# A change to a kernel

A Trainium2 kernel in Tile. Each change is traced through the code before it is run; then its result is given, and at the end why.

## The inputs

From the reference program:

~~~python
D_MODEL = 1024
BATCH = 1
SEQ = 256
DEPTH = 2
N_HEADS = 16
HEAD_DIM = D_MODEL // N_HEADS
Q_BLOCK = 128
MOBA_BLOCK = 256
MOBA_TOPK = 3
N_BUCKETS = 32
MAX_DISTANCE = 128
D_FF = 2816
N_EXPERTS = 8
TOP_K = 2
D_FF_EXPERT = 3584
N_DENSE = (DEPTH + 1) // 2
N_MOE = DEPTH // 2
RMS_EPS = 1e-6
NEG_BIG = -1e30
kernel_name = 'hybrid_stickbreak_moba_moe_block'
_drawn_inputs = setup_inputs
def setup_inputs(seed: int = 0) -> dict:
    key = jax.random.key(seed)
    ks = jax.random.split(key, 14)
    nrm = lambda k, shape, fan_in: jax.random.normal(k, shape, jnp.float32) * fan_in ** -0.5
    x = jax.random.normal(ks[0], (BATCH, SEQ, D_MODEL), jnp.float32)
    w_qkv = nrm(ks[1], (DEPTH, D_MODEL, 3 * D_MODEL), D_MODEL)
    w_o = nrm(ks[2], (DEPTH, D_MODEL, D_MODEL), D_MODEL)
    mixer_norm = 1.0 + 0.02 * jax.random.normal(ks[3], (DEPTH, D_MODEL), jnp.float32)
    ffn_norm = 1.0 + 0.02 * jax.random.normal(ks[4], (DEPTH, D_MODEL), jnp.float32)
    rel_bias = 0.5 * jax.random.normal(ks[5], (N_BUCKETS, N_HEADS), jnp.float32)
    w1 = nrm(ks[6], (N_DENSE, D_MODEL, D_FF), D_MODEL)
    w3 = nrm(ks[7], (N_DENSE, D_MODEL, D_FF), D_MODEL)
    w2 = nrm(ks[8], (N_DENSE, D_FF, D_MODEL), D_FF)
    router = nrm(ks[9], (N_MOE, D_MODEL, N_EXPERTS), D_MODEL)
    e_w1 = nrm(ks[10], (N_MOE, N_EXPERTS, D_MODEL, D_FF_EXPERT), D_MODEL)
    e_w3 = nrm(ks[11], (N_MOE, N_EXPERTS, D_MODEL, D_FF_EXPERT), D_MODEL)
    e_w2 = nrm(ks[12], (N_MOE, N_EXPERTS, D_FF_EXPERT, D_MODEL), D_FF_EXPERT)
    final_norm = 1.0 + 0.02 * jax.random.normal(ks[13], (D_MODEL,), jnp.float32)
    return {'x': x, 'w_qkv': w_qkv, 'w_o': w_o, 'mixer_norm': mixer_norm,
            'ffn_norm': ffn_norm, 'rel_bias': rel_bias, 'w1': w1, 'w3': w3, 'w2': w2,
            'router': router, 'e_w1': e_w1, 'e_w3': e_w3, 'e_w2': e_w2,
            'final_norm': final_norm}
def setup_inputs(seed=0):
    import zlib
    import numpy as np
    out = dict(_drawn_inputs(seed))
    spreads = {}
    factors = {}
    for name, (base, spread) in spreads.items():
        noise = np.random.default_rng([zlib.crc32(name.encode()), seed]).standard_normal(out[name].shape)
        drawn = base * np.exp(spread * noise) if base else spread * noise
        out[name] = __import__('jax').numpy.asarray(drawn.astype(out[name].dtype))
    for name, factor in factors.items():
        out[name] = (out[name] * factor).astype(out[name].dtype)
    return out
~~~

## The kernel

This version passes the check below. Parts that the changes do not touch are left out, as marked.

~~~python
# ... lines 1 to 3 stand in the diff
import concourse.tile as tile
from concourse import mybir
from concourse.bass import ds
from concourse._compat import with_exitstack
F32 = mybir.dt.float32
F32R = mybir.dt.float32r
BF16 = mybir.dt.bfloat16
AF = mybir.ActivationFunctionType
ALU = mybir.AluOpType
PSUM = bass.MemoryType.PSUM
P = 128
D = 1024
S = 256
NB = S // P
NC = D // P
NH = 16
DH = 64
DFF = 2816
NE = 8
DFE = 3584
FC = 512
EPS = 1e-6
BIG = 1e30
# ... lines 27 to 36 stand in the diff
    nc = tc.nc
    nc.scalar.preload_act_table_set("natural_log_exp_and_others")
    const = ctx.enter_context(tc.tile_pool(name="const", bufs=1))
    ring = ctx.enter_context(tc.tile_pool(name="ring", bufs=RING))
    split = ctx.enter_context(tc.tile_pool(name="split", bufs=4))
    act = ctx.enter_context(tc.tile_pool(name="act", bufs=1))
    small = ctx.enter_context(tc.tile_pool(name="small", bufs=2))
    psp = ctx.enter_context(tc.tile_pool(name="psp", bufs=1, space=PSUM))
    dramp = ctx.enter_context(tc.tile_pool(name="dramp", bufs=1, space=bass.MemoryType.DRAM))
    bank = [psp.tile([P, FC], F32, name=f"bank{i}") for i in range(8)]
    jobs = []
    def cols(w, f0, fn, nk=4):
        v = w.rearrange("(c p) f -> p c f", p=P)
        for c in range(0, NC, nk):
            jobs.append((v[:, c:c + nk, f0:f0 + fn], nk, fn))
    def rows(w, f0, fn):
        v = w[f0:f0 + fn].rearrange("(p j) d -> p j d", p=P)
        for j in range(0, fn // P, 2):
            jobs.append((v[:, j:j + 2], 2, D))
    def orows(w, r0, n=FC):
        v = w[r0:r0 + n].rearrange("(c p) d -> p c d", p=P)
        for j in range(0, n // P, 2):
            jobs.append((v[:, j:j + 2], 2, D))
    fcs = [(0, DFF % FC)] + [(f, FC) for f in range(DFF % FC, DFF, FC)]
    ecs = [(f, min(FC, DFE - f)) for f in range(0, DFE, FC)]
    for layer in range(2):
# ... lines 63 to 65 left out
        for g in range(2):
            orows(w_o[layer], g * 512)
        if layer == 0:
            for i, (f0, fn) in enumerate(fcs):
                cols(w1[0], f0, fn, 4 if fn == FC else 8)
                cols(w3[0], f0, fn, 4 if fn == FC else 8)
# ... lines 72 to 75 left out
    for e in range(NE):
        for f0, fn in ecs:
            cols(e_w1[0, e], f0, fn)
            cols(e_w3[0, e], f0, fn)
            if prev is not None:
                rows(e_w2[0, prev[0]], prev[1], prev[2])
            prev = (e, f0, fn)
    tail = e_w2[0, prev[0]][prev[1]:].rearrange("(p j) d -> p j d", p=P)
    jobs.append((tail[:, :, :FC], 4, FC))
    jobs.append((tail[:, :2, FC:], 2, FC))
    jobs.append((tail[:, 2:, FC:], 2, FC))
    def behind(*pairs):
        for a, b in pairs:
            if b is not None:
                tc.add_manual_dep(a.ins, b.ins.name,
# ... lines 91 to 117 stand in the diff
            k = min(nk, HALF // fn)
            for c0 in range(0, nk, k):
                wh = split.tile([P, HALF], F32R, name="wh")
                wl = split.tile([P, HALF], F32R, name="wl")
                m = k * fn
                src = t[:, c0 * fn:c0 * fn + m]
                if g is None:
                    i0 = nc.scalar.activation(wh[:, :m], src, AF.Copy)
                    i1 = nc.vector.tensor_sub(wl[:, :m], src, wh[:, :m].bitcast(F32))
                    if taken >= free:
                        behind((i0, hold[0]), (i1, hold[1]))
                else:
                    for c in range(k):
                        cs = slice(c * fn, (c + 1) * fn)
                        gc = gcol[:, g, got + c0 + c:got + c0 + c + 1]
                        i0 = nc.scalar.activation(wh[:, cs], src[:, cs], AF.Copy, scale=gc)
                        i1 = nc.vector.scalar_tensor_tensor(
                            wl[:, cs], src[:, cs], gc, wh[:, cs].bitcast(F32), op0=ALU.mult,
# ... lines 136 to 141 stand in the diff
            got += nk
        assert got == n
    def mm3(ps, s, m, start, stop):
        i0 = nc.tensor.matmul(ps, s[0], m[0], start=start, stop=False)
        nc.tensor.matmul(ps, s[0], m[1], start=False, stop=False)
        i1 = nc.tensor.matmul(ps, s[1], m[0], start=False, stop=stop)
        return i0, i1
    def split_out(src, h, l):
# ... lines 150 to 174 stand in the diff
                            pattern=[[1, P]], channel_multiplier=-1)
    iota = const.tile([P, P], BF16, name="iota")
    nc.gpsimd.iota(iota, pattern=[[1, P]], base=1, channel_multiplier=0,
                   allow_small_or_imprecise_dtypes=True)
    before = const.tile([P, NE, NE], BF16, name="before")
    nc.gpsimd.memset(before, 1.0)
    nc.gpsimd.affine_select(out=before, in_=before, compare_op=ALU.is_gt, fill=0.0, base=0,
                            pattern=[[1, NE], [-1, NE]], channel_multiplier=0)
    rv_d = dramp.tile([NH, P, NV], F32, name="rv_d")
    rb = op0.tile([N_BUCKETS, NH], F32, name="rb", bufs=1)
# ... lines 185 to 194 stand in the diff
                      ap=[[NV - 1, P], [P * NV, n], [1, S]])
# ... lines 196 to 225 stand in the diff
    def rms_row(pool, n, ps):
        for b in range(NB):
            nc.tensor.matmul(ps[:, b * P:(b + 1) * P], rms[n][b].to_broadcast([P, P]), ident,
                             start=b == 0, stop=b == NB - 1, skip_group_check=True)
        t = pool.tile([P, S], F32, name="rms_row", bufs=1)
        nc.scalar.activation(t, ps[:, :S], AF.Copy)
        return t
    def turned(ps, c, w):
        for m in range(4):
            to = ps[m // 2].rearrange("p (m b t) -> p m b t", b=NB, t=P)[:, m % 2]
            ms = slice(m * P, (m + 1) * P)
            for i, (a, z) in enumerate(((0, x_h), (0, x_l), (1, x_h))):
                nc.tensor.matmul(to, w[a][:, ms], z[:, :, c], start=c + i + m % 2 == 0,
                                 stop=c == NC - 1 and m % 2 == 1 and i == 2,
# ... lines 240 to 247 stand in the diff
        acc = [[bank[0], bank[1]], [bank[2], bank[7]]]
        qT, kT, vv = {}, {}, {}
        if not layer:
            identb = wp.tile([P, P], BF16, name="identb", bufs=1)
            nc.vector.tensor_copy(identb, ident)
            maskb = wp.tile([P, P], BF16, name="maskb", bufs=1)
# ... lines 254 to 256 left out
            tri = wp.tile([P, P], F32, name="tri", bufs=1)
            nc.gpsimd.memset(tri, -1.0)
            nc.gpsimd.affine_select(out=tri, in_=tri, compare_op=ALU.is_ge, fill=0.0, base=0,
                                    pattern=[[-1, P]], channel_multiplier=1)
            ntri = wp.tile([P, P], F32R, name="ntri", bufs=1)
            nc.vector.tensor_copy(ntri, tri)
            nones = wp.tile([P, P], F32R, name="nones", bufs=1)
# ... lines 264 to 273 stand in the diff
                for c, w in enumerate(stream(NC, layer)):
                    yield from turned(ps, c, w)
                for i in range(2):
                    nc.vector.scalar_tensor_tensor(
                        t[:, 2 * i:2 * i + 2], ps[i].rearrange("p (m t) -> p m t", t=S),
                        qs if part == 0 else 1.0,
                        row.unsqueeze(1).to_broadcast([P, 2, S]), op0=ALU.mult, op1=ALU.mult)
# ... lines 281 to 286 stand in the diff
            else:
                for c, w in enumerate(stream(NC, layer)):
                    for b in range(NB):
                        mm3(ps[b], xs(b, c), w, c == 0, c == NC - 1)
                        yield
            if part == 2:
                nc.scalar.activation(t[:, 0], ps[0], AF.Copy, scale=rs[0])
                nc.vector.tensor_scalar(t[:, 1], ps[1], rs[1], None, op0=ALU.mult)
                return
            nat = [op.tile([P, FC], F32, name="nat") for _ in range(NB)]
            nc.scalar.activation(nat[0], ps[0], AF.Copy, scale=rs[0])
            nc.vector.tensor_scalar(nat[1], ps[1], rs[1], None, op0=ALU.mult)
            for b in range(NB):
                for i in range(4):
                    nc.tensor.transpose(bank[2][:, i * P:(i + 1) * P],
                                        nat[b][:, i * P:(i + 1) * P], ident)
                nc.vector.tensor_scalar(t[:, :, b * P:(b + 1) * P],
                                        bank[2].rearrange("p (i t) -> p i t", t=P), qs, None,
                                        op0=ALU.mult)
        rot = [0]
        def next_bank(n):
            if not layer:
# ... lines 309 to 327 left out
        def stick(n):
# ... lines 329 to 332 left out
            nc.tensor.matmul(z[:, S:], k[:, P:], q[:, P:], start=False, stop=False,
                             skip_group_check=True)
            nc.tensor.matmul(z[:, :P], identb, maskb, start=False, stop=False,
                             skip_group_check=True)
            nc.tensor.matmul(z[:, S:], identb, maskb, start=False, stop=True,
                             skip_group_check=True)
# ... lines 339 to 348 left out
            for i, s in enumerate((sl, sh)):
                nc.tensor.matmul(z, ntri, s, start=False, stop=False, skip_group_check=True)
                nc.tensor.matmul(z[:, P:S], nones, s[:, S:], start=False, stop=i == 1,
                                 skip_group_check=True)
# ... lines 353 to 356 left out
        def soft(n):
# ... lines 358 to 361 left out
            nc.tensor.matmul(z[:, :P], q[:, :P], k[:, :P], start=True, stop=False,
                             skip_group_check=True)
# ... lines 364 to 368 left out
            halves = ((slice(0, P), slice(P, S)), (slice(P, 3 * P), slice(0, S)))
# ... lines 370 to 379 left out
            pt = next_bank(n)[:, :3 * P]
# ... lines 381 to 386 left out
        def w_out(g):
            def part(b, i, w):
                pr = g * 4 + i
                first = None
                for half in range(2):
                    i0, i1 = mm3(acc[b][half],
                        (oh_t[:, pr, b * P:(b + 1) * P], ol_t[:, pr, b * P:(b + 1) * P]),
                        tuple(a[:, half * FC:(half + 1) * FC] for a in w), pr == 0, pr == NC - 1)
                    first = first or i0
                return first, i1
            if g == 0:
                for i, w in enumerate(stream(4)):
                    for b in range(NB):
                        part(b, i, w)
# ... lines 401 to 403 left out
            for i in range(2):
                w = next(ws)
                for b in range(NB):
                    part(b, i, w)
                    yield
            ws = list(ws)
            for b in range(NB):
                for i in range(2):
                    first, final = part(b, i + 2, ws[i])
                if b:
                    behind((first, b0_last))
                b0_last = final
                for half in range(2):
                    hs = slice(half * FC, (half + 1) * FC)
                    nc.vector.tensor_add(ht[b][:, hs], ht[b][:, hs], acc[b][half])
                then(b)
        def chain(*gens):
            for x in gens:
                yield from x()
# ... lines 423 to 429 stand in the diff
        fill1 = w_out(0)
        fill2 = w_out(1)
        def pump(f, n):
            for _ in range(n):
                next(f, None)
        head = soft if layer else stick
        running = {}
# ... lines 437 to 442 stand in the diff
                next(running[s])
            pump(f, n // 2)
            if 0 <= s - 2 < NH:
                next(running[s - 2])
            pump(f, n - n // 2)
            if 0 <= s - 3 < NH:
                next(running.pop(s - 3), None)
        pools.close()
        mid()
        for _ in fill2:
            pass
    def gate_mul(t, p1, p3, n, rs=None):
# ... lines 455 to 457 left out
        else:
            nc.scalar.activation(t[:, :n], p1[:, :n], AF.Silu, scale=rs)
            nc.vector.scalar_tensor_tensor(t[:, :n], p3[:, :n], rs, t[:, :n], op0=ALU.mult,
                                           op1=ALU.mult)
        return t
    def hid_t(t, n, ps, a, c, apart=True):
        k = n // P
        tv = t[:, :n].rearrange("p (f j) -> p j f" if apart else "p (j f) -> p j f", j=k)
        for j in range(k):
            nc.tensor.transpose(ps[:, j * P:(j + 1) * P], tv[:, j], ident)
        split_out(ps[:, :n], a[:, :n], c[:, :n])
        return [(a[:, j * P:(j + 1) * P], c[:, j * P:(j + 1) * P]) for j in range(k)]
    def down(ps, hT, j, w, start, stop):
        for half in range(2):
            mm3(ps[half], hT[j], tuple(a[:, half * FC:(half + 1) * FC] for a in w),
                start and j == 0, stop and j == len(hT) - 1)
    def dense_ffn(pool, hold, then):
        y = [[bank[0], bank[1]], [bank[2], bank[7]]]
        pend = None
        last = len(fcs) - 1
        for i, (f0, n) in enumerate(fcs):
            if i == 0:
# ... lines 480 to 487 left out
                hT = [hid_t(hid[b], n, y[b][0], pool.tile([P, FC], F32R, name="hth"),
                            pool.tile([P, FC], F32R, name="htl"), False) for b in range(NB)]
            else:
# ... lines 491 to 495 left out
                hT = [[], []]
                for m in range(2):
                    u = [pool.tile([P, FC], F32, name="hid") for _ in range(2)]
                    for k in range(2):
                        nc.vector.tensor_mul(u[k].rearrange("p (m t) -> p m t", t=S),
                                             bank[3 + 2 * k + m].rearrange("p (m t) -> p m t", t=S),
# ... lines 502 to 505 left out
                    split_out(u[1], a, z)
                    for j in range(2):
                        for b in range(NB):
                            ts = slice(j * S + b * P, j * S + (b + 1) * P)
                            hT[b].append((a[:, ts], z[:, ts]))
            if pend is not None:
                for j, w in enumerate(stream(len(pend[0]))):
                    for b in range(NB):
                        down(y[b], pend[b], j, w, i == 1, False)
            pend = hT
        ws = list(stream(len(pend[0])))
        for b in range(NB):
            for j, w in enumerate(ws):
                down(y[b], pend[b], j, w, False, True)
            for half in range(2):
# ... lines 521 to 530 stand in the diff
    layer0.close()
    with tc.tile_pool(name="fp", bufs=4) as fp:
        dense_ffn(fp, hold, lambda b: hold.append(norm_t(b, 1)))
    mp = ctx.enter_context(tc.tile_pool(name="mp", bufs=1))
    rt = mp.tile([P, NC, NE], F32, name="rt")
    nc.gpsimd.dma_start(rt, router[0].rearrange("(c p) e -> p c e", p=P))
    nc.vector.tensor_mul(rt, rt, gcol[:, 3].unsqueeze(2).to_broadcast([P, NC, NE]))
    lg = mp.tile([P, NB, NE], F32, name="lg")
# ... lines 539 to 558 stand in the diff
        eq = mp.tile([P, NE, NE], BF16, name="eq")
        nc.vector.tensor_tensor(eq, oth, own, op=ALU.is_equal)
        nc.vector.tensor_mul(eq, eq, before)
# ... lines 562 to 582 stand in the diff
            nc.gpsimd.dma_start(t, src.partition_broadcast(P))
            gains.append(t)
    tiles = {}
    def bias(pool, n):
# ... lines 587 to 607 stand in the diff
    ex = mp.tile([P, 3, NB], F32, name="ex")
    gate = mp.tile([P, NB, NE], F32, name="gate")
    def gates():
        for i in range(2):
            behind((nc.vector.tensor_scalar(isk[:, i], rank, float(i), None, op0=ALU.is_equal),
                    held[1]))
            for b in range(NB):
                nc.vector.scalar_tensor_tensor(top[:, i, b], lg[:, b], rms[3][b], isk[:, i, b],
                                               op0=ALU.mult, op1=ALU.mult)
# ... lines 617 to 619 left out
        nc.vector.tensor_scalar(ex[:, 1], ex[:, 0], 1.0, None, op0=ALU.add)
        nc.vector.reciprocal(ex[:, 1], ex[:, 1])
        nc.vector.tensor_mul(ex[:, 2], ex[:, 0], ex[:, 1])
        for b in range(NB):
            nc.vector.tensor_scalar(gate[:, b], isk[:, 0, b], ex[:, 1, b:b + 1], None,
# ... lines 625 to 655 stand in the diff
        for b in range(NB):
            nc.tensor.matmul(ps[:, S:S + 1], pe[:, b].bitcast(F32), gate[:, b, e:e + 1],
# ... lines 658 to 664 stand in the diff
        nc.scalar.activation(yh, y[half], AF.Copy, scale=gs)
# ... lines 666 to 672 stand in the diff
            yh, yl = split_y(half, gs, out)
            for b in range(NB):
                ps = bank[7] if n % 2 else bank[2]
                n += 1
                nc.tensor.matmul(ps, pt[:, b], yl, start=True, stop=False)
                i0 = nc.tensor.matmul(ps, pt[:, b], yh, start=False, stop=True)
# ... lines 679 to 692 stand in the diff
            for bk in (b1, b3):
                if bk == b3:
                    held[:] = None, None
# ... lines 696 to 702 stand in the diff
                    down(y, hT, j, w, pend[0] == 0, pend[0] == len(ecs) - 1)
# ... lines 704 to 710 stand in the diff
                    for b in range(NB):
                        nc.tensor.matmul(cps[:, :NE], ones, sel[:, b], start=b == 0,
                                         stop=b == NB - 1)
                    most = mp.tile([P, 1], F32, name="most")
                    nc.vector.tensor_reduce(most, cps[:, :NE], axis=mybir.AxisListType.X,
                                            op=ALU.max)
# ... lines 717 to 730 stand in the diff
        nc.sync.dma_start(row[half][:1],
                          final_norm[half * FC:(half + 1) * FC].unsqueeze(0))
    most_v = nc.values_load(most_i[0:1, 0:1], min_val=0, max_val=S)
    def rest(e):
        gs = ep.tile([P, 1], F32, name="gs")
        scr = ring.tile([P, GRAN], F32, name="raw")
        scr2 = ring.tile([P, GRAN], F32, name="raw")
        pe = scr2[:, D + S:D + 2 * S].rearrange("p (b t) -> p b t", t=P)
        xe = scr2[:, :D].rearrange("p (c t) -> p c t", t=P)
        pt = scr2[:, D:D + S].rearrange("p (b t) -> p b t", t=P)
        for b in range(NB):
            nc.vector.tensor_scalar(pe[:, b], iota, pos2[:, b, ds(e, 1)], None, op0=ALU.is_equal)
        for b in range(NB):
            nc.tensor.transpose(bank[2][:, b * P:(b + 1) * P], pe[:, b], ident)
        nc.vector.tensor_copy(pt.rearrange("p b t -> p (b t)"), bank[2][:, :S])
        ge = ep.tile([P, NB], F32, name="ge")
# ... lines 747 to 750 left out
        nc.vector.tensor_copy(gs, bank[7][:, :1])
        for i in range(2):
            for c in range(4):
                cc = 4 * i + c
                for b in range(NB):
                    nc.tensor.matmul(bank[3 + i][:, c * P:(c + 1) * P],
                                     hn[b][:, cc * P:(cc + 1) * P], pe[:, b],
                                     start=b == 0 and c == 0, stop=b == NB - 1 and c == 3,
                                     skip_group_check=True)
            nc.vector.tensor_copy(xe[:, 4 * i:4 * i + 4].rearrange("p c t -> p (c t)"),
                                  bank[3 + i])
        for i, (f0, n) in enumerate(ecs):
# ... lines 763 to 765 left out
                    t = ring.tile([P, GRAN], F32, name="raw")
# ... lines 767 to 772 left out
            hT = scr[:, D:D + FC]
            hv = hid.rearrange("p (f j) -> p j f", j=4)
            for j in range(4):
                nc.tensor.transpose(bank[2][:, j * P:(j + 1) * P], hv[:, j], ident)
            nc.vector.tensor_copy(hT, bank[2])
            wv = e_w2[0][ds(e, 1), f0:f0 + n].rearrange("o (p j) d -> p (o j) d", p=P)
            for j in range(0, 4, 2):
                t = ring.tile([P, GRAN], F32, name="raw")
                tv = t.rearrange("p (c f) -> p c f", f=D)
                nc.sync.dma_start(tv, wv[:, j:j + 2])
                for k in range(2):
                    for half in range(2):
                        nc.tensor.matmul(bank[5 + half], hT[:, (j + k) * P:(j + k + 1) * P],
                                         tv[:, k, half * FC:(half + 1) * FC],
                                         start=i == 0 and j + k == 0,
                                         stop=i == len(ecs) - 1 and j + k == 3)
        yf = scr[:, :D]
        for half in range(2):
            hs = slice(half * FC, (half + 1) * FC)
            nc.vector.tensor_scalar(yf[:, hs], bank[5 + half], gs, None, op0=ALU.mult)
            for b in range(NB):
                nc.tensor.matmul(bank[3 + b], pt[:, b], yf[:, hs], start=True, stop=True)
                nc.vector.tensor_add(ht[b][:, hs], ht[b][:, hs], bank[3 + b])
    with tc.If(most_v > P):
        with tc.For_i(0, NE) as e:
            rest(e)
    ss = small.tile([P, NB, 2], F32, name="ss2")
    for half in range(2):
# ... lines 801 to 807 stand in the diff
                                 accum_out=ss[:, b, half:half + 1])
    for b in range(NB):
        behind((nc.vector.tensor_mul(ht[b][:, :FC], ht[b][:, :FC], bank[3]), i1))
        ms = small.tile([P, 1], F32, name="ms")
        nc.vector.tensor_scalar(ms, ss[:, b, 0:1], 1.0 / D, EPS, op0=ALU.mult, op1=ALU.add)
        i1 = nc.vector.scalar_tensor_tensor(ms, ss[:, b, 1:2], 1.0 / D, ms, op0=ALU.mult,
# ... lines 814 to 816 left out
        nc.scalar.activation(hn[b][:, :FC], ht[b][:, :FC], AF.Copy, scale=rs)
        nc.sync.dma_start(out[0, b * P:(b + 1) * P, :FC], hn[b][:, :FC])
        nc.vector.scalar_tensor_tensor(hn[b][:, FC:], ht[b][:, FC:], rs, bank[4],
                                       op0=ALU.mult, op1=ALU.mult)
        nc.sync.dma_start(out[0, b * P:(b + 1) * P, FC:], hn[b][:, FC:])
_INS = ['x', 'w_qkv', 'w_o', 'mixer_norm', 'ffn_norm', 'rel_bias', 'w1', 'w3', 'w2', 'router',
        'e_w1', 'e_w3', 'e_w2', 'final_norm']
_OUTS = [((1, S, D), 'float32')]
def _bucket_onehot():
    import numpy as np
    dist = np.arange(S - 1, -1, -1)
# ... lines 828 to 833 left out
def kernel(**inputs):
# ... lines 835 to 842 left out
    for name, a in given:
        arrays[f"in_{name}_dram"] = a
        args.append(nc.dram_tensor(f"in_{name}_dram", a.shape, _mybir.dt.from_np(a.dtype), kind="ExternalInput").ap())
    for i, (shape, dtype) in enumerate(_OUTS):
        dt = _mybir.dt.from_np(_np.dtype(dtype))
        args.append(nc.dram_tensor(f"out_{i}_dram", shape, dt, kind="ExternalOutput").ap())
# ... lines 849 to 853 left out
~~~

## The check

Each version is built for the chip and then run in the instruction-level simulator with its race detector on. The run must end, and the outputs must be finite and agree with the reference within bounds. A version can fail by a data race, a semaphore race, a deadlock, NaN or inf, wrong values, a read of memory that it has not written, or a refusal by the build. The simulator fills memory that was never written with NaN and refuses most reads of bytes that still belong to an earlier tile. Tile gives a tile its slot at its first write; tiles of one tag take their slots in the order in which the code first writes them, while other ready work may be reordered; a deadlock over slots is found when the kernel is built. The race detector takes semaphore waits and drains, with what follows from them, as order. Queue order serves between TensorE's matmuls and transposes, except in the row-tile case below; on another engine it does not order a compute instruction's write after an earlier compute instruction's read, whatever the distance. It also counts as data races, when nothing orders them, two engines on one PSUM bank and 32-partition quadrant, reads included; two matmuls from different row tiles of one tiling mode into one bank and quadrant; and two Pool instructions in which different Q7 cores both read or both write the same 16 partitions, the cores being counted from each operand's start partition. A wait on an engine's compute instruction covers its earlier compute instructions. Most reads of SBUF or PSUM bytes last written under another tensor's name are refused, padding included.

## Change 1, to the kernel above

~~~diff
--- before.py
+++ after.py
@@ -1,3 +1,4 @@
+import collections
 import math
 from contextlib import ExitStack
 import concourse.bass as bass
@@ -27,10 +28,13 @@
 N_BUCKETS = 32
 MAX_DISTANCE = 128
 RING = 9
-RING2 = 6
+RING1, RING2, RING3 = 1, 3, 3
 GRAN = 2048
 HALF = GRAN // 2
 NV = 384
+WARM = 6
+WARMS = 1, 1, 1
+MIDDLE = 6
 @with_exitstack
 def block_kernel(ctx: ExitStack, tc: tile.TileContext, x, w_qkv, w_o, mixer_norm, ffn_norm,
                  rel_bias, w1, w3, w2, router, e_w1, e_w3, e_w2, final_norm, onehot, out):
@@ -91,27 +95,28 @@
                                   mybir.DependencyInfo(mybir.DependencyClass.NoSync,
                                                        mybir.DependencyReason.DATA),
                                   reason="issue order")
-    held = [None, None]
+    held, recent = [None, None], [None]
     loaded, n_loaded, n_used = [], [0], [0]
-    more = []
+    slots_of = collections.deque([ring] * RING)
+    def more_ring(name, n, side=None):
+        pool = tc.tile_pool(name=name, bufs=n, side=side, reuse_waits="tile")
+        slots_of.extendleft([ctx.enter_context(pool)] * n)
+        load_ahead()
     def load_next():
-        i = n_loaded[0]
-        if i >= len(jobs):
-            return
-        src, nk, fn = jobs[i]
-        if more and (i - more[1]) % (RING + RING2) < RING2:
-            t = more[0].tile([P, GRAN], F32, name="raw2")
-        else:
-            t = ring.tile([P, GRAN], F32, name="raw")
+        src, nk, fn = jobs[n_loaded[0]]
+        pool = slots_of.popleft()
+        slots_of.append(pool)
+        t = pool.tile([P, GRAN], F32, name="raw")
         nc.sync.dma_start(t[:, :nk * fn].rearrange("p (c f) -> p c f", f=fn), src)
         loaded.append(t)
         n_loaded[0] += 1
+    def load_ahead():
+        while n_loaded[0] < min(n_used[0] + len(slots_of), len(jobs)):
+            load_next()
     def stream(n, g=None, hold=(None, None), free=2):
         got = taken = 0
         while got < n:
-            ahead = RING + (RING2 if more else 0)
-            while n_loaded[0] < min(n_used[0] + ahead, len(jobs)):
-                load_next()
+            load_ahead()
             t = loaded[n_used[0]]
             _, nk, fn = jobs[n_used[0]]
             n_used[0] += 1
@@ -136,6 +141,7 @@
                             op1=ALU.subtract)
                         if taken >= free:
                             behind((i0, hold[0]), (i1, hold[1]))
+                recent[0] = i0
                 taken += 1
                 for c in range(k):
                     yield wh[:, c * fn:(c + 1) * fn], wl[:, c * fn:(c + 1) * fn]
@@ -150,25 +156,38 @@
         return (nc.scalar.activation(h, src, AF.Copy),
                 nc.vector.tensor_sub(l, src, h.bitcast(F32)))
     ht = [act.tile([P, D], F32, name=f"h{b}") for b in range(NB)]
+    op = ctx.enter_context(tc.tile_pool(name="op", bufs=2))
+    oh_t, ol_t = (op.tile([P, NC, S], F32R, name=n, bufs=1) for n in ("oh_t", "ol_t"))
+    xpool = ExitStack()
+    xp = xpool.enter_context(tc.tile_pool(name="xp", bufs=1, side="right"))
     layer0 = ExitStack()
     op0 = layer0.enter_context(tc.tile_pool(name="op0", bufs=2))
     grow = op0.tile([4 * NC, P], F32, name="grow", bufs=1)
     nc.scalar.dma_start(grow[:2 * NC], mixer_norm.rearrange("l (c p) -> (l c) p", p=P))
     nc.scalar.dma_start(grow[2 * NC:], ffn_norm.rearrange("l (c p) -> (l c) p", p=P))
     for b in range(NB):
-        nc.sync.dma_start(ht[b], x[0, b * P:(b + 1) * P])
+        for hs in (slice(0, FC), slice(FC, D)):
+            nc.sync.dma_start(ht[b][:, hs], x[0, b * P:(b + 1) * P, hs])
         load_next()
+    ones = const.tile([P, P], BF16, name="ones")
+    nc.vector.memset(ones, 1.0)
+    def warm(n, ps, after=None):
+        i0 = after
+        for _ in range(n):
+            i0 = nc.tensor.matmul(ps, ones, ones.unsqueeze(1).to_broadcast([P, 4, P]),
+                                  start=True, stop=True)
+            behind((i0, after))
+        return i0
+    warm(WARM, bank[6])
     ident = const.tile([P, P], F32, name="ident")
     nc.gpsimd.memset(ident, 0.0)
     nc.gpsimd.affine_select(out=ident, in_=ident, compare_op=ALU.not_equal, fill=1.0, base=0,
                             pattern=[[-1, P]], channel_multiplier=1)
-    nc.tensor.transpose(bank[7][:, :4 * NC], grow, ident[:4 * NC, :4 * NC])
+    warm(4, bank[6], nc.tensor.transpose(bank[7][:, :4 * NC], grow, ident[:4 * NC, :4 * NC]))
     gcol = const.tile([P, 4, NC], F32, name="gcol")
     nc.vector.tensor_copy(gcol.rearrange("p n c -> p (n c)"), bank[7][:, :4 * NC])
     mhalf = const.tile([P, 1], F32, name="mhalf")
     nc.gpsimd.memset(mhalf, -0.5)
-    ones = const.tile([P, P], BF16, name="ones")
-    nc.gpsimd.memset(ones, 1.0)
     stri = const.tile([P, P], BF16, name="stri")
     nc.gpsimd.memset(stri, 1.0)
     nc.gpsimd.affine_select(out=stri, in_=stri, compare_op=ALU.is_gt, fill=0.0, base=0,
@@ -185,10 +204,11 @@
     nc.gpsimd.dma_start(rb, rel_bias)
     oh = op0.tile([N_BUCKETS, S], F32, name="oh", bufs=1)
     nc.gpsimd.dma_start(oh, onehot)
-    nc.tensor.matmul(bank[7][:NH, :S], rb, oh, start=True, stop=True)
     rv = op0.tile([NH, NV], F32, name="rv", bufs=1)
     nc.gpsimd.memset(rv[:, S:], BIG)
-    nc.vector.tensor_scalar(rv[:, :S], bank[7][:NH, :S], -1.0, None, op0=ALU.mult)
+    def bias_rows():
+        nc.tensor.matmul(bank[7][:NH, :S], rb, oh, start=True, stop=True)
+        nc.vector.tensor_scalar(rv[:, :S], bank[7][:NH, :S], -1.0, None, op0=ALU.mult)
     def bias_tile(pool, h0, n):
         t = pool.tile([P, n, S], F32, name="bias")
         src = bass.AP(tensor=rv_d.tensor, offset=rv_d.offset + h0 * P * NV + P - 1,
@@ -196,30 +216,32 @@
         nc.gpsimd.dma_start(t, src)
         return t
     hn = [act.tile([P, D], F32, name=f"hn{b}") for b in range(NB)]
-    x_h = act.tile([P, NB, NC, P], F32R, name="x_h")
-    x_l = act.tile([P, NB, NC, P], F32R, name="x_l")
+    x_h = xp.tile([P, NB, NC, P], F32R, name="x_h")
+    x_l = xp.tile([P, NB, NC, P], F32R, name="x_l")
     xh, xl = ([t[:, b] for b in range(NB)] for t in (x_h, x_l))
     rms = [[const.tile([P, 1], F32, name=f"rms{n}{b}") for b in range(NB)] for n in range(4)]
     def rnorm(b, n):
         ss = small.tile([P, 1], F32, name="ss")
-        tmp = xl[b].rearrange("p c t -> p (c t)") if n == 3 else hn[b]
+        tmp = sp[1][:, :D] if n == 3 else hn[b]
         i0 = nc.scalar.activation(tmp, ht[b], AF.Square, accum_out=ss)
         ms = small.tile([P, 1], F32, name="ms")
         nc.vector.tensor_scalar(ms, ss, 1.0 / D, EPS, op0=ALU.mult, op1=ALU.add)
         nc.gpsimd.tensor_tensor(rms[n][b], ms, mhalf, op=ALU.pow)
         return i0
+    turned_last = [None]
     def turn(b, i):
         ps = bank[3 + 2 * b + i]
         for c in range(4):
-            nc.tensor.transpose(ps[:, c * P:(c + 1) * P],
+            turned_last[0] = nc.tensor.transpose(ps[:, c * P:(c + 1) * P],
                                 ht[b][:, (4 * i + c) * P:(4 * i + c + 1) * P], ident)
         return ps
-    def norm_t(b, n):
+    def norm_t(b, n, rms_too=True):
         for i in range(2):
             i0, i1 = split_out(turn(b, i),
                                xh[b][:, 4 * i:4 * i + 4].rearrange("p c t -> p (c t)"),
                                xl[b][:, 4 * i:4 * i + 4].rearrange("p c t -> p (c t)"))
-        behind((rnorm(b, n), i0))
+        if rms_too:
+            behind((rnorm(b, n), i0))
         return i0, i1
     def xs(b, c):
         return xh[b][:, c], xl[b][:, c]
@@ -240,8 +262,9 @@
                                  skip_group_check=True)
             if m % 2:
                 yield
-    def attention(layer, op, oh_t, ol_t, hold, bias, late, mid, then):
-        pools = ExitStack()
+    def attention(layer, hold, bias, early, late, mid, then):
+        first, pools = ExitStack(), ExitStack()
+        gp = first.enter_context(tc.tile_pool(name=f"gp{layer}", bufs=1, side="right"))
         wp = pools.enter_context(tc.tile_pool(name=f"wp{layer}", bufs=2))
         rs = rms[layer]
         qs = -0.125 if layer else 0.125
@@ -264,10 +287,10 @@
             nc.vector.tensor_scalar(nones, ones, -1.0, None, op0=ALU.mult)
         def project(g, part, banks=(0, 1)):
             if part == 2:
-                t = wp.tile([P, NB, FC], F32, name="v")
+                t = (wp if g else gp).tile([P, NB, FC], F32, name="v", bufs=1)
                 vv[g] = t
             else:
-                t = wp.tile([P, 4, S], F32, name="qT" if part == 0 else "kT")
+                t = (wp if g else gp).tile([P, 4, S], F32, name="qT" if part == 0 else "kT", bufs=1)
                 (qT, kT)[part][g] = t
             ps = [bank[i] for i in banks]
             if part < 2 and (g, part) != (0, 0):
@@ -281,6 +304,9 @@
                 return
             if (g, part) == (0, 0):
                 ws = list(stream(NC, layer, hold[0]))
+                if not layer:
+                    for b in range(NB):
+                        behind((rnorm(b, 0), recent[0]))
                 for b in range(NB):
                     for c, w in enumerate(ws):
                         mm3(ps[b], xs(b, c), w, c == 0, c == NC - 1)
@@ -423,7 +449,8 @@
         for _ in project(0, 0):
             pass
         row = rms_row(wp, layer, bank[7])
-        for _ in project(0, 1):
+        early()
+        for _ in project(0, 1, (5, 6)):
             pass
         fill0 = chain(lambda: project(0, 2), lambda: project(1, 0), lambda: project(1, 1),
                       lambda: project(1, 2))
@@ -437,6 +464,7 @@
         for s in range(NH + 3):
             f, n = (fill0, 7 if s < 8 else 4) if s < 11 else (fill1, 2) if s < 15 else (fill2, 1)
             if s == 12:
+                first.close()
                 late()
             if s < NH:
                 running[s] = head(s)
@@ -521,10 +549,9 @@
                 hs = slice(half * FC, (half + 1) * FC)
                 nc.vector.tensor_add(ht[b][:, hs], ht[b][:, hs], y[b][half])
             then(b)
-    hold = [norm_t(b, 0) for b in range(NB)]
-    def heads_out(pool):
-        return [pool.tile([P, NC, S], F32R, name=n, bufs=1) for n in ("oh_t", "ol_t")]
-    attention(0, op0, *heads_out(op0), hold, None, lambda: None, lambda: None,
+    hold = [norm_t(b, 0, False) for b in range(NB)]
+    sp = [t.rearrange("p c t -> p (c t)") for t in (oh_t, ol_t)]
+    attention(0, hold, None, bias_rows, lambda: None, lambda: None,
               lambda b: hold.append(norm_t(b, 2)))
     hold = hold[2:]
     nc.gpsimd.dma_start(rv_d, rv.unsqueeze(1).to_broadcast([NH, P, NV]))
@@ -539,20 +566,20 @@
     rank = mp.tile([P, NB, NE], F32, name="rank")
     sel = mp.tile([P, NB, NE], BF16, name="sel")
     slot = mp.tile([P, NB, NE], F32, name="slot")
-    def route(b):
+    raws = [None, None, None]
+    def logits(b, after, between=None):
         lps = bank[0][:, b * NE:(b + 1) * NE]
-        for i in range(2):
-            ps = turn(b, i)
-            xt = hn[b][:, i * FC:(i + 1) * FC]
-            if i:
-                nc.vector.tensor_copy(xt, ps)
-            else:
-                i0 = nc.scalar.activation(xt, ps, AF.Copy)
-            for c in range(4):
-                nc.tensor.matmul(lps, xt[:, c * P:(c + 1) * P], rt[:, 4 * i + c],
-                                 start=c + i == 0, stop=c == 3 and i == 1)
-        behind((rnorm(b, 3), i0))
-        nc.vector.tensor_copy(lg[:, b], lps)
+        for c in range(NC):
+            if c == MIDDLE and between:
+                i0 = between()
+                behind((i0, after))
+                after = i0
+            i0 = nc.tensor.matmul(lps, hn[b][:, c * P:(c + 1) * P], rt[:, c], start=c == 0,
+                                  stop=c == NC - 1)
+            behind((i0, after))
+            after = i0
+        return i0, nc.vector.tensor_copy(lg[:, b], lps)
+    def ranks(b):
         oth = lg[:, b].unsqueeze(1).to_broadcast([P, NE, NE])
         own = lg[:, b].unsqueeze(2).to_broadcast([P, NE, NE])
         gt = mp.tile([P, NE, NE], BF16, name="gt")
@@ -562,21 +589,55 @@
         nc.vector.tensor_tensor(gt, oth, own, op=ALU.is_gt)
         nc.vector.tensor_add(gt, gt, eq)
         nc.vector.tensor_reduce(rank[:, b], gt, axis=mybir.AxisListType.X, op=ALU.add)
-        nc.vector.tensor_scalar(sel[:, b], rank[:, b], 2.0, None, op0=ALU.is_lt)
-        pps = bank[4 if b == 0 else 6][:, :NE]
+        return nc.vector.tensor_scalar(sel[:, b], rank[:, b], 2.0, None, op0=ALU.is_lt)
+    def numbers(b):
+        pps = bank[5 + b][:, :NE]
         if b:
             nc.tensor.matmul(pps, ones, sel[:, 0], start=True, stop=False)
-        i1 = nc.tensor.matmul(pps, stri, sel[:, b], start=b == 0, stop=True)
+        i0 = nc.tensor.matmul(pps, stri, sel[:, b], start=b == 0, stop=True)
         nc.vector.scalar_tensor_tensor(slot[:, b], pps, 1.0, sel[:, b], op0=ALU.add,
-                                            op1=ALU.mult)
-        for half in range(2):
-            hs = slice(half * FC, (half + 1) * FC)
-            i0 = nc.scalar.activation(hn[b][:, hs], ht[b][:, hs], AF.Copy, scale=rms[3][b])
-            nc.gpsimd.tensor_mul(hn[b][:, hs], hn[b][:, hs], gains[half])
-        held[0] = i0
-        counted.append(i1)
+                                       op1=ALU.mult)
+        return i0
+    def normed(b, half, dve):
+        hs = slice(half * FC, (half + 1) * FC)
+        if dve:
+            return nc.vector.scalar_tensor_tensor(hn[b][:, hs], ht[b][:, hs], rms[3][b],
+                                                  gains[half], op0=ALU.mult, op1=ALU.mult)
+        i0 = nc.scalar.activation(hn[b][:, hs], ht[b][:, hs], AF.Copy, scale=rms[3][b])
+        nc.gpsimd.tensor_mul(hn[b][:, hs], hn[b][:, hs], gains[half])
+        return i0
+    def route(b):
+        for i in range(2):
+            ps = turn(b, i)
+            xt = hn[b][:, i * FC:(i + 1) * FC]
+            if i and b:
+                nc.vector.tensor_copy(xt, ps)
+            else:
+                i0 = nc.scalar.activation(xt, ps, AF.Copy)
+        raws[b] = i0
+        if not b:
+            warm(WARMS[0], bank[1])
+            return
+        squares = [rnorm(0, 3), rnorm(1, 3)]
+        behind((squares[0], raws[1]), (squares[1], squares[0]))
+        i0, _ = logits(0, turned_last[0])
+        i0 = warm(WARMS[1], bank[7], i0)
+        r0 = ranks(0)
+        behind((normed(0, 0, True), r0))
+        i0, _ = logits(1, i0, lambda: numbers(0))
+        i0 = warm(WARMS[2], bank[7], i0)
+        i1 = normed(0, 1, False)
+        behind((i1, squares[1]))
+        i2 = normed(1, 0, False)
+        behind((i2, i1))
+        r1 = ranks(1)
+        behind((normed(1, 1, True), r1))
+        held[0] = i2
+        raws[2] = i0
     counted, gains = [], []
     def load_gains():
+        xpool.close()
+        more_ring("ring3", RING3, "right")
         for half in range(2):
             t = op.tile([P, FC], F32, name="nat")
             src = ffn_norm[1, half * FC:(half + 1) * FC]
@@ -587,21 +648,15 @@
         if n % 2 == 0:
             tiles[n // 2] = bias_tile(pool, n, 2)
         return tiles[n // 2][:, n % 2]
-    def more_ring():
-        more.extend([ctx.enter_context(tc.tile_pool(name="ring2", bufs=RING2)), n_loaded[0]])
-        while n_loaded[0] < n_used[0] + RING + RING2:
-            load_next()
-    op = ctx.enter_context(tc.tile_pool(name="op1", bufs=2))
-    oh_t, ol_t = heads_out(op)
-    attention(1, op, oh_t, ol_t, hold[2:], bias, load_gains, more_ring, route)
+    more_ring("ring1", RING1)
+    attention(1, hold[2:], bias, lambda: None, load_gains, lambda: more_ring("ring2", RING2), route)
     ep = ctx.enter_context(tc.tile_pool(name="ep", bufs=2))
-    sp = [t.rearrange("p c t -> p (c t)") for t in (oh_t, ol_t)]
-    hts = [[sp[1][:, (2 * i + j) * FC:(2 * i + j + 1) * FC] for j in range(2)] for i in range(2)]
-    ys = [sp[0][:, i * FC:(i + 1) * FC] for i in range(2)]
-    pes = [sp[0][:, D + (2 + i) * S:D + (3 + i) * S].rearrange("p (b t) -> p b t", t=P)
-           for i in range(2)]
-    pts = [sp[0][:, D + i * S:D + (i + 1) * S].rearrange("p (b t) -> p b t", t=P)
-           for i in range(2)]
+    eh, el = (sp[0][:, i * D:(i + 1) * D].rearrange("p (c t) -> p c t", t=P) for i in range(2))
+    hts = [sp[1][:, i * FC:(i + 1) * FC] for i in range(2)]
+    ys = [ep.tile([P, FC], F32R, name=n, bufs=1) for n in ("yh", "yl")]
+    pe, pt = (sp[1][:, D + i * S:D + (i + 1) * S].rearrange("p (b t) -> p b t", t=P)
+              for i in range(2))
+    one = sp[1][:1, D + 2 * S:D + 2 * S + P]
     top = mp.tile([P, 2, NB, NE], F32, name="top")
     tv = mp.tile([P, 2, NB], F32, name="tv")
     isk = mp.tile([P, 2, NB, NE], F32, name="isk")
@@ -625,31 +680,38 @@
                                     op0=ALU.mult)
             nc.vector.scalar_tensor_tensor(gate[:, b], isk[:, 1, b], ex[:, 2, b:b + 1],
                                            gate[:, b], op0=ALU.mult, op1=ALU.add)
-    def gather(e, banks, later=None):
-        eh, el = xh[e % 2], xl[e % 2]
-        pe = pes[e % 2]
-        for b in range(NB):
-            i1 = nc.vector.tensor_scalar(pe[:, b], iota, slot[:, b, e:e + 1], None,
-                                         op0=ALU.is_equal)
+    def gather(e, banks, later):
+        def mark(b):
+            return nc.vector.tensor_scalar(pe[:, b], iota, slot[:, b, e:e + 1], None,
+                                           op0=ALU.is_equal)
+        def part(b, i, later):
+            ps = bank[banks[i]]
+            for c in range(4):
+                cc = 4 * i + c
+                i0 = nc.tensor.matmul(ps[:, c * P:(c + 1) * P], hn[b][:, cc * P:(cc + 1) * P],
+                                      pe[:, b].bitcast(F32), start=b == 0 and c == 0,
+                                      stop=b == NB - 1 and c == 3, skip_group_check=True)
+                behind((i0, later))
+        def done(i):
+            split_out(bank[banks[i]], eh[:, 4 * i:4 * i + 4].rearrange("p c t -> p (c t)"),
+                      el[:, 4 * i:4 * i + 4].rearrange("p c t -> p (c t)"))
+        mark(0)
         if e == 0:
-            held[1] = i1
-        for i in range(2):
-            ps = bank[banks[i]]
-            for b in range(NB):
-                for c in range(4):
-                    cc = 4 * i + c
-                    i0 = nc.tensor.matmul(ps[:, c * P:(c + 1) * P],
-                                          hn[b][:, cc * P:(cc + 1) * P], pe[:, b].bitcast(F32),
-                                          start=b == 0 and c == 0, stop=b == NB - 1 and c == 3,
-                                          skip_group_check=True)
-                    if e or i or c > 1:
-                        behind((i0, later))
-            split_out(ps, eh[:, 4 * i:4 * i + 4].rearrange("p c t -> p (c t)"),
-                      el[:, 4 * i:4 * i + 4].rearrange("p c t -> p (c t)"))
-        return eh, el, pe
-    def slots(e, pe):
+            part(0, 0, later)
+            later = numbers(1)
+            part(0, 1, later)
+            held[1] = mark(1)
+            for i in range(2):
+                part(1, i, later)
+                done(i)
+        else:
+            mark(1)
+            for i in range(2):
+                for b in range(NB):
+                    part(b, i, later)
+                done(i)
+    def slots(e):
         ps = bank[2]
-        pt = pts[e % 2]
         gs = ep.tile([P, 1], F32, name="gs")
         for b in range(NB):
             nc.tensor.transpose(ps[:, b * P:(b + 1) * P], pe[:, b].bitcast(F32), ident)
@@ -658,7 +720,7 @@
                              start=b == 0, stop=b == NB - 1, skip_group_check=True)
         nc.scalar.activation(pt.rearrange("p b t -> p (b t)"), ps[:, :S], AF.Copy)
         nc.scalar.activation(gs, ps[:, S:S + 1], AF.Copy)
-        return pt, gs
+        return gs
     y = [bank[0], bank[1]]
     def split_y(half, gs, out):
         yh, yl = out
@@ -666,7 +728,7 @@
         nc.vector.scalar_tensor_tensor(yl, y[half], gs, yh.bitcast(F32), op0=ALU.mult,
                                        op1=ALU.subtract)
         return yh, yl
-    def scatter(pt, gs, halves=(0, 1), out=ys):
+    def scatter(gs, halves=(0, 1), out=ys):
         n = 0
         for half in halves:
             hs = slice(half * FC, (half + 1) * FC)
@@ -679,14 +741,11 @@
                 i1 = nc.vector.tensor_add(ht[b][:, hs], ht[b][:, hs], ps)
         return i0, i1
     pend, done = None, None
-    eh, el, pe = gather(0, (3, 4), counted[1])
-    nxt = None
+    gather(0, (3, 4), raws[2])
     k = 0
     most_v = None
     pos2 = mp.tile([P, NB, NE], F32, name="pos2")
     for e in range(NE):
-        if e:
-            eh, el, pe = nxt
         for i, (f0, n) in enumerate(ecs):
             b1, b3 = (5, 6) if k % 2 == 0 else (3, 4)
             k += 1
@@ -696,7 +755,9 @@
                 for c, w in enumerate(stream(NC, hold=held)):
                     _, last = mm3(bank[bk], (eh[:, c], el[:, c]), w, c == 0, c == NC - 1)
                 if pend is not None and bk == b1:
-                    hT = hid_t(pend[1], FC, bank[pend[2]], *hts[k % 2])
+                    hT = hid_t(pend[1], FC, bank[pend[2]], *hts)
+            if i == len(ecs) - 1 and e + 1 < NE:
+                gather(e + 1, (2, 7), last)
             t = gate_mul(op.tile([P, FC], F32, name="nat"), bank[b1], bank[b3], n)
             if pend is not None:
                 for j, w in enumerate(stream(4)):
@@ -704,7 +765,7 @@
             pend = (i, t, b1)
             if i == 0:
                 if done is not None:
-                    scatter(*done)
+                    scatter(done)
                 else:
                     gates()
                     cps = bank[2]
@@ -717,14 +778,9 @@
                     most_i = mp.tile([P, 1], mybir.dt.int32, name="most_i")
                     nc.vector.tensor_copy(most_i, most)
                     nc.vector.tensor_scalar(pos2, slot, -float(P), None, op0=ALU.add)
-                    place = slots(e, pe)
-                done = place
-            if i == 3 and e + 1 < NE:
-                nxt = gather(e + 1, (2, 7), last)
-                place = slots(e + 1, nxt[2])
-    hT = hid_t(pend[1], FC, bank[pend[2]], *hts[(k + 1) % 2])
+                done = slots(e)
+    hT = hid_t(pend[1], FC, bank[pend[2]], *(sp[0][:, i * FC:(i + 1) * FC] for i in range(2)))
     row = [op.tile([P, FC], F32, name="nat") for _ in range(2)]
-    one = pes[NE % 2][:1, 0]
     nc.gpsimd.tensor_scalar(one, ident[:1], 0.0, 1.0, op0=ALU.mult, op1=ALU.add)
     one = one.bitcast(F32)
     for half in range(2):
@@ -801,7 +857,7 @@
         hs = slice(half * FC, (half + 1) * FC)
         for j, w in enumerate(stream(4)):
             mm3(y[half], hT[j], w, False, j == 3)
-        i0, i1 = scatter(*done, (half,), (ys, hts[k % 2])[half])
+        i0, i1 = scatter(done, (half,), hts if half else ys)
         behind((nc.tensor.matmul(bank[3 + half], one, row[half][:1], start=True, stop=True), i0))
         for b in range(NB):
             nc.scalar.activation(hn[b][:, hs], ht[b][:, hs], AF.Square,
~~~

### Trace

1. Hunks in the diff's order:
   - Constants: rings of 1, 3 and 3 slots; warm-up counts; `MIDDLE = 6`.
   - Loader: deque `slots_of`, `more_ring`, `load_ahead`, one tag `raw` per pool.
   - `recent[0]` keeps the last split's ACT instruction.
   - `op` is moved out and lives throughout; `x_h`/`x_l` go to right-side `xp`; x arrives in halves; `warm` writes banks 6, 1 and 7.
   - `bias_rows` is deferred (bank 7); `rnorm(b, 3)` scribbles on `ol_t`.
   - `attention`: right-side `gp`, closed at s == 12; group-0 q/k/v live there; `project(0, 1)` on banks 5 and 6.
   - `route` becomes logits, ranks, numbers, normed.
   - MoE: `eh`/`el` on `oh_t`; `hts`, `pe`, `pt`, `one` on `ol_t`; `ys` in `ep`; `gather` at the last chunk, `slots` at i == 0.

2. Loader. Does a load ever take a slot whose tile is still needed? The deque starts with 9 entries. Job i pops the front and appends it, so with L entries the slot's previous job is i−L. `load_ahead` loads i < n_used+L, hence i−L < n_used, already taken. `extendleft` of n entries makes the next n loads use new slots, then the oldest slot. If `more_ring` runs while a `stream` generator is suspended, the one extra load aims at job n_used−1, whose second half may not be split yet. That load waits for the old tile's release, which depends on all accessors. Those later splits do not need the load, so no cycle forms. Lengths go 9, 10, 13, 16; each pool's turns stay cyclic, so tag order matches slot order.

3. Pool order. Right side: `xp`, `gp0` (closed at s = 12), `gp1` (closed at s = 12), `xp` closed in `load_gains`, then `ring3`. That is last in, first out. Left: `op`, `op0`, `wp0`; `pools.close()`, `layer0.close()`; `fp`; `mp`; `ring1`; `wp1`, closed before `mid()` opens `ring2`; `ep`. Nested on both sides.

4. Is x or group-0 q/k/v used after s = 12? `fill0` gets 8·7 + 3·4 = 68 pumps. Its four projections yield 16 each, 64 in all, so the 65th finishes it within s < 11. Head 7 starts at s = 7 and gets its last `next` at s = 10. Heads 8 to 15 use `wp` tiles. Later `xh`/`xl` uses are removed: `rnorm` uses `sp[1]`, `gather` uses `sp[0]`. The printed part of `rest` uses `scr`. No stale read follows.

5. Space, final phase in KiB: `ring` 72, `split` 32, `ht` and `hn` 16, `op` 16+4, `ring1` 8, `ring2` 24, `ring3` 24, `ys` 4: 200. Const: ident 512 B, gcol 128, ones/stri/iota 768, before 128, eight rms, about 1.8 KiB with padding. `mp` is about 1.2 KiB, `ep`'s small tiles well under 1. That is about 204 of the roughly 208 the Trainium skill gives as usable. The old final phase had 204 before the small tiles, so this is smaller. During layer 1, `gp` takes 12 of the former 24 for q/k/v, so the sum grows by `ring1`'s 8; the remaining `wp1` tiles are left out and the total cannot be formed. `ring3` (24) fits in the 28 freed on the right.

6. Deferred layer-0 norms. Who writes `rms[0]` before its readers? `rnorm(b, 0)` is emitted inside `project(0, 0)` after `list(stream(...))`; `nat` and `rms_row` come later. `list` holds eight pairs in 8/2 = 4 split tiles per tag, and there are 4 buffers. The edge behind `recent[0]` points back to a split that needs no norm.

7. `bias_rows`: bank 7 follows `rms_row`'s copy; `rv[:, :S]` is written before the `rv_d` DMA emitted after attention 0, and `op0` is open until `layer0.close()`. `project(0, 1)` on banks 5 and 6 follows `split_out`'s reads of the turned x there; Tile's bank-level dependencies order these.

8. `warm`: `ones` is memset by VectorE before use; output is 512 fp32, one bank. The 4×128 moving pattern matches 512 outputs in count. Could a warm matmul hit a live accumulator? Bank 6 is early and unused; bank 1 comes in `route(0)` after both adds of b = 0; bank 7 comes in `route(1)` after b = 1's adds. Each later group there begins with `start=True`.

9. `route(1)` by hand. `logits(0)`: eight matmuls into bank 0 columns 0–7, copied to `lg`. `ranks(0)` gives `sel[:, 0]`. `logits(1)` runs c = 0..5 into columns 8–15, then `numbers(0)` (bank 5), then c = 6, 7. Does the b = 1 `start` harm b = 0? It clears bits, not data, and group 0 is closed. Is there a cycle? `numbers(0)` needs `ranks(0)`, which needs only logits 0. `normed` for b is emitted after `logits(b)` reads the raw `hn[b]`. Both squares write `ol_t` after `w_out`'s last reads, on one engine with tracked deps.

10. `gather(0)`: `mark(0)` reads slot 0; `part(0, 0)`; `numbers(1)`; `part(0, 1)`; `mark(1)` reads slot 1, just written; `part(1, i)` closes banks 3 and 4, then `done(i)`. `held[1] = mark(1)` depends on no weight split, so `stream`'s hold edge makes no loop. `held[0]` is `normed(1, 0)` on ACT, likewise upstream.

11. Expert loop with single `pe`, `pt`, `hts`. For e: i = 0 ends the previous expert's `down`, then `scatter(done)` reads the old `pt`, then `slots(e)` reads `pe` and rewrites `pt`. At i = 6 both weight streams have emitted their reads of `eh`/`el` before `gather(e + 1)` rewrites `pe`, `eh`, `el` on banks 2 and 7. For e = 0, `gates()` writes `gate` before `slots(0)`. At e = 7 no gather is issued.

12. Tail. `hid_t` writes `sp[0][:, :1024]`, over `eh` after its last matmul. Half 0 scatters through `ys`, half 1 through `hts`, whose last reader, `down` of chunk 5, is emitted earlier. `one` is columns 1536–1663 of `ol_t`, clear of `pt` (1280–1535), written by GpSimd in SBUF, which is legal.

13. Weighing. No step ended in a fault. The riskiest access is `ring3` over the x and q/k/v bytes; it is closed by `fill0`'s 64 yields within 68 pumps, and by `first.close()` and `xpool.close()` before the pool opens. Remaining doubt lies in unprinted `wp1` tiles against 8 KiB of growth. The forecast is a pass.

Verdict before the run: it passes the check (chance of passing: 77 in 100).

### Result

The version passed the check.

## Why change 1 passed

A near version read memory that it had not written, or went out of bounds:

~~~text
RuntimeError: Attempt to read data for sbuf tensor slot_3320 (id: 429) accessed memory that's potentially conflicting with
  - rms_row_1538 (line 252, id: 219)
~~~

From that version to this one:

~~~diff
--- before.py
+++ after.py
@@ -681,12 +681,9 @@
             nc.vector.scalar_tensor_tensor(gate[:, b], isk[:, 1, b], ex[:, 2, b:b + 1],
                                            gate[:, b], op0=ALU.mult, op1=ALU.add)
-    def gather(e, banks, later=None):
-        for b in range(NB):
-            i1 = nc.vector.tensor_scalar(pe[:, b], iota, slot[:, b, e:e + 1], None,
-                                         op0=ALU.is_equal)
-        if e == 0:
-            held[1] = i1
-        def part(b, i):
-            first = None
+    def gather(e, banks, later):
+        def mark(b):
+            return nc.vector.tensor_scalar(pe[:, b], iota, slot[:, b, e:e + 1], None,
+                                           op0=ALU.is_equal)
+        def part(b, i, later):
             ps = bank[banks[i]]
             for c in range(4):
@@ -695,20 +692,23 @@
                                       pe[:, b].bitcast(F32), start=b == 0 and c == 0,
                                       stop=b == NB - 1 and c == 3, skip_group_check=True)
-                first = first or i0
-                if e or b:
-                    behind((i0, later))
-            return first, i0
+                behind((i0, later))
+        def done(i):
+            split_out(bank[banks[i]], eh[:, 4 * i:4 * i + 4].rearrange("p c t -> p (c t)"),
+                      el[:, 4 * i:4 * i + 4].rearrange("p c t -> p (c t)"))
+        mark(0)
         if e == 0:
-            behind((part(0, 0)[0], later))
-            i0 = numbers(1)
-            behind((part(0, 1)[0], i0))
-            later = i0
-        for i in range(2):
-            ps = bank[banks[i]]
-            for b in range(NB):
-                if e or b:
-                    part(b, i)
-            split_out(ps, eh[:, 4 * i:4 * i + 4].rearrange("p c t -> p (c t)"),
-                      el[:, 4 * i:4 * i + 4].rearrange("p c t -> p (c t)"))
+            part(0, 0, later)
+            later = numbers(1)
+            part(0, 1, later)
+            held[1] = mark(1)
+            for i in range(2):
+                part(1, i, later)
+                done(i)
+        else:
+            mark(1)
+            for i in range(2):
+                for b in range(NB):
+                    part(b, i, later)
+                done(i)
     def slots(e):
         ps = bank[2]
~~~

The place where the near version broke is `slot`. It is written in two halves, by `numbers(0)` inside `logits(1, ...)` and by `numbers(1)`, which this version calls only inside `gather(0)`. `mark(b)` reads `slot[:, b, e:e + 1]`, so `mark(1)` must be emitted after `numbers(1)`. In the passing code the order is `mark(0)`, `part(0, 0, later)`, `later = numbers(1)`, `part(0, 1, later)`, `held[1] = mark(1)`. Tile tracks a read after a write only when the write is emitted first.

The near version emitted `for b in range(NB)` with both compares at the head of `gather`, and called `numbers(1)` afterwards. For e = 0, b = 1 it read a half of `slot` that nothing had written. The simulator refused it: `slot_3320` conflicts with `rms_row_1538`, an earlier tile whose bytes lay there. The message names `slot` but not the reading line; the compare for b = 1 is the only printed read of that half ahead of `numbers(1)`, and it is the read the diff moves behind that call.

The deciding rule is the check's: most reads of SBUF or PSUM bytes last written under another tensor's name are refused, this compare's among them. For e above 0 both halves are already written, so the `else` branch may mark both at once.

On a chip. No chip run of this version is shown, and a pass in the simulator leaves that open.

The trace in hindsight. The forecast was right. Step 10 decided it: it runs `gather(0)` in emission order and notes that "`mark(1)` reads slot 1, just written", which is the order the near version broke. Recounted without difference: 64 yields against 68 pumps, 200 KiB before const and small tiles, 204 in the old version, deque lengths 9, 10, 13, 16, and `one` at columns 1536–1663. Step 4's claim that heads 8 to 15 use `wp` tiles rests on left-out lines of `stick` and `soft`; step 5 left the layer-1 total open because tiles are unprinted. The pass settles that doubt about space: the kernel built. Step 13 named `ring3` as riskiest and did not single out `slot`.

To carry over. When a producer call such as `numbers(1)` is moved into a later helper, check each slice its consumers read there, index by index for the first trip: a loop over all b placed ahead of the call reads the half not yet written.
